# A change to a kernel

A Trainium2 kernel in Tile. Each change is traced through the code before it is run; then its result is given, and at the end why.

## The inputs

From the reference program:

~~~python
D_MODEL = 1024
BATCH = 1
SEQ = 512
DEPTH = 1
A_HEADS = 8
A_GROUPS = 2
A_HPG = A_HEADS // A_GROUPS
HEAD_DIM = 64
A_WIDTH = A_HEADS * HEAD_DIM
KV_WIDTH = A_GROUPS * HEAD_DIM
CMP_BLOCK = 32
CMP_STRIDE = 16
CMP_HIDDEN = 128
SLC_BLOCK = 64
SLC_TOP_N = 16
WINDOW = 512
Q_BLOCK = 128
ROPE_THETA = 10000.0
FORCE_SCORE = 1e30
B_HEADS = 4
B_KDIM = 128
B_VDIM = 128
B_FWIDTH = B_HEADS * B_KDIM
B_WIDTH = B_HEADS * B_VDIM
CHUNK = 64
NORM_EPS = 1e-5
IN_SPLITS = (A_WIDTH,
             6 * KV_WIDTH,
             A_HEADS * 3,
             A_WIDTH,
             B_FWIDTH,
             B_FWIDTH,
             B_WIDTH,
             B_WIDTH,
             D_MODEL,
             D_MODEL)
IN_WIDTH = sum(IN_SPLITS)
SPLIT_POINTS = tuple(int(v) for v in np.cumsum(IN_SPLITS)[:-1])
kernel_name = "nsa_hgrn2_gated_parallel_deepnorm"
_drawn_inputs = setup_inputs
def setup_inputs(seed: int = 0) -> dict:
    key = jax.random.key(seed)
    ks = jax.random.split(key, 20)
    beta = (8 * DEPTH) ** -0.25
    nrm = lambda k, shape, s: jax.random.normal(k, shape, jnp.float32) * s
    return {
        "x": nrm(ks[0], (BATCH, SEQ, D_MODEL), 1.0),
        "w_in": nrm(ks[1], (DEPTH, D_MODEL, IN_WIDTH), D_MODEL ** -0.5),
        "b_in": nrm(ks[2], (DEPTH, IN_WIDTH), 0.01),
        "pe_cmp_k": nrm(ks[3], (DEPTH, CMP_BLOCK, HEAD_DIM), 0.1),
        "w_cmp_k1": nrm(ks[4], (DEPTH, CMP_BLOCK * HEAD_DIM, CMP_HIDDEN), (CMP_BLOCK * HEAD_DIM) ** -0.5),
        "w_cmp_k2": nrm(ks[5], (DEPTH, CMP_HIDDEN, HEAD_DIM), CMP_HIDDEN ** -0.5),
        "pe_cmp_v": nrm(ks[6], (DEPTH, CMP_BLOCK, HEAD_DIM), 0.1),
        "w_cmp_v1": nrm(ks[7], (DEPTH, CMP_BLOCK * HEAD_DIM, CMP_HIDDEN), (CMP_BLOCK * HEAD_DIM) ** -0.5),
        "w_cmp_v2": nrm(ks[8], (DEPTH, CMP_HIDDEN, HEAD_DIM), CMP_HIDDEN ** -0.5),
        "hgrn_lb_logits": nrm(ks[9], (DEPTH + 1, B_FWIDTH), 0.1),
        "hgrn_norm_g": 1.0 + nrm(ks[10], (DEPTH, B_WIDTH), 0.01),
        "w_branch_a": nrm(ks[11], (DEPTH, A_WIDTH, D_MODEL), beta * A_WIDTH ** -0.5),
        "w_branch_b": nrm(ks[12], (DEPTH, B_WIDTH, D_MODEL), beta * B_WIDTH ** -0.5),
        "w_out": nrm(ks[13], (DEPTH, D_MODEL, D_MODEL), beta * D_MODEL ** -0.5),
        "ln_g": 1.0 + nrm(ks[14], (DEPTH, D_MODEL), 0.01),
        "ln_b": nrm(ks[15], (DEPTH, D_MODEL), 0.01),
    }
def setup_inputs(seed=0):
    import zlib
    import numpy as np
    out = dict(_drawn_inputs(seed))
    spreads = {}
    factors = {'b_in': 8.0,
     'pe_cmp_k': 8.0,
     'w_cmp_k1': 8.0,
     'w_cmp_k2': 8.0,
     'pe_cmp_v': 8.0,
     'w_cmp_v1': 5.123,
     'w_cmp_v2': 4.009,
     'hgrn_lb_logits': 8.0,
     'hgrn_norm_g': 8.0,
     'w_branch_a': 2.974,
     'ln_g': 5.75,
     'ln_b': 5.727}
    for name, (base, spread) in spreads.items():
        noise = np.random.default_rng([zlib.crc32(name.encode()), seed]).standard_normal(out[name].shape)
        drawn = base * np.exp(spread * noise) if base else spread * noise
        out[name] = __import__('jax').numpy.asarray(drawn.astype(out[name].dtype))
    for name, factor in factors.items():
        out[name] = (out[name] * factor).astype(out[name].dtype)
    return out
~~~

## The kernel

This version passes the check below. Parts that the changes do not touch are left out, as marked.

~~~python
from contextlib import ExitStack
import numpy as np
import concourse.bass as bass
import concourse.tile as tile
from concourse import mybir
from concourse._compat import with_exitstack
F32 = mybir.dt.float32
F32R = mybir.dt.float32r
I32 = mybir.dt.int32
AF = mybir.ActivationFunctionType
ALU = mybir.AluOpType
AX = mybir.AxisListType
S = 512
DM = 1024
P = 128
KT = DM // P
# ... lines 17 to 23 stand in the diff
    0, 512, 1280, 1304, 1816, 2328, 2840, 3352, 3864, 4888)
C_END = 5912
_COLS = {"kcmp": C_KV, "vcmp": C_KV + 128, "kslc": C_KV + 256, "v0": C_KV + 384,
         "kwin": C_KV + 512, "v1": C_KV + 640}
# ... lines 28 to 34 stand in the diff
NB = 4 + len(M_TILES)
NV, PV = 256 + 24, 320
BRANCH = [("b", 0), ("b", 2), ("b", 4), ("a", 0), ("a", 2), ("b", 6), ("a", 4), ("a", 6)]
def _columns(name):
# ... lines 39 to 42 left out
O_LB = NB
O_NG = O_LB + 8
O_PEK = O_NG + 4
O_PEV = O_PEK + 16
# ... lines 47 to 57 stand in the diff
        for run in list(self.runs):
            if run[1] <= self.now:
                wait = next(run[0], None)
                if wait is None:
                    self.runs.remove(run)
                else:
                    run[1] = self.now + wait
        for work in self.late:
# ... lines 66 to 71 stand in the diff
@with_exitstack
def layer_kernel(ctx: ExitStack, tc: tile.TileContext, xT, xn, w0, wi, wf, wv, small, brow, consts,
                 w1, w2, wbr, wout, lng, lnb, out):
    nc = tc.nc
    V, A, G = nc.vector, nc.scalar, nc.gpsimd
    class T:
        @staticmethod
        def matmul(*a, **k):
            return tc.keep_in_program_order(nc.tensor.matmul(*a, **k))
        @staticmethod
        def transpose(*a, **k):
            return tc.keep_in_program_order(nc.tensor.transpose(*a, **k))
    def dma(o, i):
# ... lines 85 to 92 stand in the diff
    pst = ctx.enter_context(tc.tile_pool(name="pst", bufs=2, space=bass.MemoryType.PSUM))
    pso = ctx.enter_context(tc.tile_pool(name="pso", bufs=2, space=bass.MemoryType.PSUM))
# ... lines 95 to 101 stand in the diff
        return pa.tile([P, 512], F32, name="pa", tag="pa")
    def PS():
        return pss.tile([P, 512], F32, name="pss", tag="pss")
    def PT():
        return pst.tile([P, 512], F32, name="pst", tag="pst")
    def PO():
        return pso.tile([P, 512], F32, name="pso", tag="pso")
    def dma_act(o, i):
        tc.keep_in_program_order(A.dma_start(o, i))
    def act_set(name):
        return tc.keep_in_program_order(A.preload_act_table_set(name)).ins
    def split2(src, dst_hi, dst_lo):
        A.copy(dst_hi, src)
        V.tensor_tensor(dst_lo, src, dst_hi.bitcast(F32), ALU.subtract)
    first = T2(), T2()
    halves = slice(0, 256), slice(256, 512)
    for n in halves:
        dma(first[0][:, n], xT[:, 0, n])
        dma_act(first[1][:, n], w0[0][:, n])
# ... lines 121 to 123 left out
    warm = PO()
    for _ in range(7):
        T.matmul(warm[:, 0:128], zero, zero, start=True, stop=True)
    sml = cst.tile([P, O_END], F32, name="sml")
    con = cst.tile([P, K_SM], F32, name="con")
    xh, xl = [], []
    fps = [PO(), PO(), PS(), PS()]
    for kt in range(KT):
        xr, wr = first if kt == 0 else (T2(), T2())
        if kt:
            dma(xr, xT[:, kt])
            dma(wr, w0[kt])
        if kt == 4:
            dma(sml, small)
        h, l, wh, wl = T2(dt=F32R), T2(dt=F32R), T2(dt=F32R), T2(dt=F32R)
        xh.append(h)
        xl.append(l)
        if kt == 0:
            for n in halves:
                A.copy(h[:, n], xr[:, n])
                tc.keep_in_program_order(V.tensor_copy(wh[:, n], wr[:, n]))
                tc.keep_in_program_order(V.tensor_tensor(l[:, n], xr[:, n], h[:, n].bitcast(F32), ALU.subtract))
                tc.keep_in_program_order(V.tensor_tensor(wl[:, n], wr[:, n], wh[:, n].bitcast(F32), ALU.subtract))
            for i, j in ((0, 0), (1, 0), (0, 1), (1, 1)):
                for a, b in ((wh, h), (wh, l), (wl, h)):
                    for m in (2 * j, 2 * j + 1):
                        T.matmul(fps[m][:, halves[i]], a[:, 128 * m:128 * m + 128], b[:, halves[i]],
                                 start=i == 0 and a is wh and b is h, stop=False)
# ... lines 152 to 161 left out
    raws, parts = {}, {}
    def load(i):
        if i < len(order) and i not in raws:
            raws[i] = strm.tile([P, 1024], F32, name="wraw", tag="wraw")
            dma(raws[i], wf[i] if i < len(M_TILES) else wbr[i - len(M_TILES)])
    def split(i):
        if i < len(order) and i not in parts:
            hi = strm.tile([P, 1024], F32R, name="whi", tag="whi")
            lo = strm.tile([P, 1024], F32R, name="wlo", tag="wlo")
            split2(raws[i], hi, lo)
            parts[i] = hi, lo
    for i in range(3):
        load(i)
    smask, cosT, sinT, amask = [T2() for _ in range(4)]
    dma(con, consts[:, 0:K_SM])
    for i, t in enumerate((smask, cosT, sinT, amask)):
        dma(t, consts[:, K_SM + 512 * i:K_SM + 512 * i + 512])
    ident = con[:, K_ID:K_ID + 128]
# ... lines 180 to 184 left out
    ones = cst.tile([P, 32], F32, name="ones")
    G.memset(ones, 1.0 / 128.0)
    hbias = cst.tile([P, NB], F32, name="hbias")
    epst = cst.tile([P, 1], F32, name="epst")
    G.memset(epst, EPS)
    V.tensor_scalar(hbias, sml[:, 0:NB], 0.5, None, ALU.mult)
    attn_sb = [T2() for _ in range(4)]
    for t in attn_sb:
        G.memset(t, 0.0)
    kcB = cst.tile([P, 32], F32, name="kcB")
    vv = cst.tile([P, 4, 2, 256], F32R, name="vv")
    asum = cst.tile([P, 4, 512], F32, name="asum")
    vcB = cst.tile([P, 128], F32, name="vcB")
    split(0)
    sig_f = []
    for m in range(4):
        s = T2()
        A.activation(s, fps[m], AF.Sigmoid, bias=bias(m))
        sig_f.append(s)
    split(1)
    weave = _Weave()
    def proj(name):
        i = M_INDEX[name]
        load(i + 3)
        split(i + 2)
        hi, lo = parts[i]
        ps = PA()
        for kt in range(KT):
            if kt % 2 == 0:
                weave.tick()
            c = slice(128 * kt, 128 * kt + 128)
# ... lines 216 to 274 stand in the diff
        ps = PA()
        for kt in range(KT):
            if kt % 2 == 0:
                weave.tick()
            T.matmul(ps, xh[kt][:, c], wis[kt][0], start=kt == 0, stop=False)
            T.matmul(ps, xh[kt][:, c], wis[kt][1], start=False, stop=False)
            T.matmul(ps, xl[kt][:, c], wis[kt][0], start=False, stop=kt == KT - 1)
        v = T2()
        tc.keep_in_program_order(V.tensor_tensor(v, ps, bri, ALU.add))
        vi.append(v)
    vtail = []
    def split_vtail():
        for k in range(2):
            raw, hi, lo = T2(NV), T2(NV, F32R), T2(NV, F32R)
            dma(raw, wv[k])
            split2(raw, hi, lo)
            vtail.append((hi, lo))
    def proj_v():
        i = M_INDEX["v0"]
        load(i + 3)
        split(i + 2)
        load(i + 4)
        for tt in range(4):
            c = slice(128 * tt, 128 * tt + 128)
            ps = PA()
            for kt in range(KT):
                if kt % 4 == 0:
                    weave.tick()
                if kt < 6:
                    n = slice(PV * (kt % 3), PV * (kt % 3) + NV)
                    hi, lo = (t[:, n] for t in parts[i + kt // 3])
                else:
                    hi, lo = vtail[kt - 6]
                T.matmul(ps[:, 0:NV], xh[kt][:, c], hi, start=kt == 0, stop=False)
                T.matmul(ps[:, 0:NV], xh[kt][:, c], lo, start=False, stop=False)
                T.matmul(ps[:, 0:NV], xl[kt][:, c], hi, start=False, stop=kt == KT - 1)
            v = T2(NV)
            tc.keep_in_program_order(V.tensor_tensor(v, ps[:, 0:NV], brv, ALU.add))
            vd = vv[:, tt].rearrange("p b (g c) -> p b g c", c=64)
            v4 = v[:, 0:256].rearrange("p (b g c) -> p b g c", b=2, c=64)
            split2(v4, vd[:, :, 0:4:3], vd[:, :, 1:3])
            G.tensor_copy(gat[:, tt], v[:, 256:NV])
            vts.append(vv[:, tt])
        gates()
        split(i + 3)
    def silu_tile(name):
        ps, m = proj(name)
        s, dst = T2(), T2()
        A.activation(s, ps, AF.Sigmoid, bias=bias(m))
        V.scalar_tensor_tensor(dst, ps, bias(m), s, ALU.add, ALU.mult)
        return dst
    def evac(name):
        ps, m = proj(name)
        r = T2()
        A.activation(r, ps, AF.Identity, bias=bias(m))
# ... lines 330 to 333 left out
        ps = PT()
# ... lines 335 to 354 left out
    def hgrn(h):
# ... lines 356 to 365 left out
        eb, e1, e2 = T2(), T2(), T2()
# ... lines 367 to 388 left out
        ps = transpose4(e2, 3)
# ... lines 390 to 394 left out
        at = attn_sb[h]
# ... lines 396 to 405 left out
        st = T2()
# ... lines 407 to 424 left out
    def hgrn_norm():
        while len(osq) < 4:
            yield 1
        yield D["n0"]
        pm = PS()
# ... lines 430 to 432 left out
        V.tensor_scalar(rs, pm, EPS, None, ALU.add)
        yield D["n1"]
# ... lines 435 to 438 left out
        exps.append(act_set("exp_and_others"))
        rms = []
        for h in range(4):
            rms.append(T2())
            for b in range(4):
                dma(rms[h][32 * b:32 * b + 32], rs[32 * h:32 * h + 32])
            yield 3
        yield D["n2"] - 9
        for h in range(4):
            while "zb%d" % h not in zs:
                yield 1
            o = osq[h][0]
            G.tensor_tensor(o, o, rms[h], ALU.mult)
# ... lines 452 to 454 left out
            split2(o, *ob[h])
            yield 1
    def cmp_hidden(a, de):
        tt = T2()
        for g in range(2):
            for r in range(2):
                dma(tt[64 * r:64 * r + 64, 256 * g:256 * g + 256],
# ... lines 462 to 464 left out
        for t in mvv:
            G.memset(t[:, :, :, 31], 0.0)
        yield D["c0"]
        pe = sml[:, (O_PEK, O_PEV)[a]:(O_PEK, O_PEV)[a] + 16]
        ttv = tt.rearrange("p (g n e) -> p g n e", g=2, e=8)
        for jh in range(2):
            V.tensor_tensor(mvv[jh][:, :, :, 0:31], ttv[:, :, jh:jh + 31].rearrange("p g n e -> p e g n"),
                            pe[:, 8 * jh:8 * jh + 8].unsqueeze(2).unsqueeze(3).to_broadcast([P, 8, 2, 31]),
                            ALU.add)
        mvs[a] = mv
    mvs, ready = [None, None], set()
    def cmp_kv():
# ... lines 477 to 482 stand in the diff
                T.matmul(hp[64 * a:64 * a + 64, 0:128], mvs[a][j // 8][:, 64 * (j % 8):64 * (j % 8) + 64],
                         w1s[a][j // 4][:, 128 * (j % 4):128 * (j % 4) + 128], start=j == 0, stop=j == 15)
            if j == 7:
                yield 1
        he, hs = T2(128), T2(128)
        A.activation(he, hp[:, 0:128], AF.Exp, scale=-1.0)
        V.tensor_scalar(he, he, 1.0, None, ALU.add)
# ... lines 490 to 495 stand in the diff
        V.tensor_copy(hT[:, 0:64], ps[:, 0:64])
# ... lines 497 to 502 stand in the diff
            T.matmul(ps[:, 64 + 64 * g:128 + 64 * g], hT[:, 64 + 128 * g:192 + 128 * g], w2s[:, 128:192],
                     start=False, stop=g == 1)
        for g in range(2):
            V.tensor_copy(kcB[64 * g:64 * g + 64], ps[64 * g:64 * g + 64, 32 * g:32 * g + 32])
        A.copy(vcB, ps[:, 64:192])
        ready.add("cmp")
    gat = cst.tile([P, 4, 24], F32, name="gat")
    gv = gat.rearrange("p i (h b) -> p i h b", b=3)
    def gates():
        gflat = gat.rearrange("p i c -> p (i c)")
        A.activation(gflat, gflat, AF.Exp, scale=-1.0)
        V.tensor_scalar(gflat, gflat, 1.0, 2.0, ALU.add, ALU.mult)
        V.reciprocal(gflat, gflat)
        V.tensor_tensor(gv[:, :, :, 0], gv[:, :, :, 0], rvalid.unsqueeze(2).to_broadcast([P, 4, 8]), ALU.mult)
        ready.add("gates")
    def rope(raw):
        rot, r = T2(), T2()
        for b in range(4):
            dma(rot[32 * b:32 * b + 32], raw[32 * (b ^ 1):32 * (b ^ 1) + 32])
        V.tensor_tensor(r, raw, cosT, ALU.mult)
        return r, rot
    KH = cst.tile([P, 2, 512], F32R, name="kh")
    KL = cst.tile([P, 2, 512], F32R, name="kl")
    def keys(br, raw):
        r, rot = rope(raw)
        yield D["r0"]
        V.tensor_tensor(rot, rot, sinT, ALU.mult)
        V.tensor_tensor(r, r, rot, ALU.add)
        split2(r, KH[:, br], KL[:, br])
        ready.add("keys%d" % br)
    QAB = {}
    def queries(m, q):
        r, rot = rope(q)
        yield D["r0"]
        V.tensor_tensor(rot, rot, sinT, ALU.mult)
        V.tensor_tensor(r, r, rot, ALU.add)
        QAB[m] = T2(dt=F32R), T2(dt=F32R)
# ... lines 540 to 547 stand in the diff
                gs = slice(64 * g, 64 * g + 64)
                T.matmul(pg[g][32 * m:32 * m + 32], kcB[gs], qraw[m][gs], start=True, stop=True)
        sT = T2(), T2()
        A.copy(sT[0], pg[0])
        V.tensor_copy(sT[1], pg[1])
        yield D["p2"]
# ... lines 554 to 559 stand in the diff
        V.tensor_tensor(s.rearrange("p (i m n) -> p i m n", i=4, n=32),
                        ps.rearrange("p (i m n) -> p i m n", i=4, n=32),
                        cmask.unsqueeze(2).to_broadcast([P, 4, 4, 32]), ALU.add)
        mx = SM(16, "mx")
        V.tensor_reduce(mx, s3, AX.X, ALU.max)
        V.tensor_tensor(s3, s3, mx.unsqueeze(2).to_broadcast([P, 16, 32]), ALU.subtract)
        A.activation(s, s, AF.Exp, scale=0.125)
        yield D["p0"]
        while "gates" not in ready:
            yield 1
        V.tensor_reduce(mx, s3, AX.X, ALU.add)
        V.reciprocal(mx, mx)
        mxm = mx.rearrange("p (i m) -> p i m", i=4)
# ... lines 573 to 649 stand in the diff
                rows = slice(32 * m, 32 * m + 32)
                T.matmul(pc[m][64 * g:64 * g + 64], vcB[rows, 64 * g:64 * g + 64], PTc[g][rows],
# ... lines 652 to 747 stand in the diff
                yield 1
            r = asum[:, m]
            V.tensor_tensor(r, r, zs["za%d" % m], ALU.mult)
            oa[m] = T2(dt=F32R), T2(dt=F32R)
            split2(r, *oa[m])
            yield 1
    oa = [None] * 4
    vi, vts, wis = [], [], []
    bri, brv = T2(), T2(NV)
# ... lines 757 to 772 stand in the diff
            dma(w1s[a][j], w1[a, :, 512 * j:512 * j + 512])
    nat = act_set("natural_log_exp_and_others")
    with tc.issue_after(nat):
        lower_bounds()
        for h in range(4):
            k, lf = T2(), T2()
            fg = sig_f[h]
            V.tensor_scalar(fg, fg, oml[:, h:h + 1], lb[:, h:h + 1], ALU.mult, ALU.add)
            V.tensor_scalar(k, fg, -1.0, 1.0, ALU.mult, ALU.add)
            A.activation(lf, fg, AF.Ln)
            klf[h] = k, lf
    exps.append(act_set("exp_and_others"))
    def cmp_tile(a, name):
        ps, m = proj(name)
# ... lines 787 to 789 left out
        weave.start(cmp_hidden(a, de))
    qraw = []
    def q_tile(m):
        qraw.append(evac("q%d" % m))
        weave.start(queries(m, qraw[m]))
    for t in range(4):
        weave.start(hgrn(t), D["h0"])
        proj_i(t)
    for name in SEQ:
        if name[1:] == "cmp":
            cmp_tile("kv".index(name[0]), name)
            if name[0] == "v":
                weave.start(cmp_kv())
            continue
        if name[0] == "k":
            weave.start(keys(int(name == "kwin"), evac(name)))
            continue
        if name[0] == "q":
            m = int(name[1])
            if m == 0:
                split_vtail()
            q_tile(m)
            if m == 1:
# ... lines 813 to 825 stand in the diff
            A.activation(t, ps, AF.Tanh, bias=hbias[:, m:m + 1], scale=0.5)
        V.scalar_tensor_tensor(z, t, 1.0, z, ALU.add, ALU.mult)
        zs[name] = z
    wo, woraw = [], {}
    def load_out(kt):
        if 0 <= kt < 8:
            woraw[kt] = [T2(), T2()]
            for hf in range(2):
                dma(woraw[kt][hf], wout[kt, :, 512 * hf:512 * hf + 512])
    def minus_mean(src, scale=1.0):
        s = SM(2, "rsum")
        for hf in range(2):
            A.activation(src[hf], src[hf], AF.Identity, scale=scale, accum_out=s[:, hf:hf + 1])
        nm = SM(1, "nm")
        V.tensor_scalar(nm, s[:, 0:1], s[:, 1:2], -1.0 / DM, ALU.add, ALU.mult)
        return nm
# ... lines 842 to 844 left out
    def split_out(kt):
        hl = [(T2(dt=F32R), T2(dt=F32R)) for _ in range(2)]
        nm = wmean[kt]
        for raw, (hi, lo) in zip(woraw[kt], hl):
            A.activation(hi, raw, AF.Identity, bias=nm)
            V.scalar_tensor_tensor(lo, raw, nm, hi.bitcast(F32), ALU.add, ALU.subtract)
        wo.append(hl)
# ... lines 852 to 855 left out
            split_out(n)
        if 0 <= n + 1 < 8:
            mean_out(n + 1)
    gm = {}
# ... lines 860 to 866 stand in the diff
            out_ahead(2 * i + "ab".index(c) - 16)
    y, rb = [], {}
    lg, lbn = [T2(), T2()], [T2(), T2()]
    for n, (mix, m0) in enumerate(BRANCH):
        i = len(M_TILES) + n
        load(i + 3)
        split(i + 2)
        hi, lo = parts[i]
        if mix == "a" and m0 == 0:
            weave.drain()
        for m in (m0, m0 + 1):
            ps = (PA, PS)[m % 2]()
            for kt in range(4):
                if kt % 2 == 0:
                    weave.tick()
                o4 = (oa if mix == "a" else ob)[kt]
                c = slice(512 * (m - m0) + 128 * kt, 512 * (m - m0) + 128 * kt + 128)
                T.matmul(ps, hi[:, c], o4[0], start=kt == 0, stop=False)
                T.matmul(ps, hi[:, c], o4[1], start=False, stop=False)
                T.matmul(ps, lo[:, c], o4[0], start=False, stop=kt == 3)
            r = T2()
            V.scalar_tensor_tensor(r, gm["g%s%d" % (mix, m)], 1.0, ps, ALU.add, ALU.mult)
            if mix == "b":
                rb[m] = r
            else:
                V.tensor_tensor(r, r, rb[m], ALU.add)
                hl = T2(dt=F32R), T2(dt=F32R)
                split2(r, *hl)
                y.append(hl)
        out_ahead(n)
    for hf in range(2):
        n = slice(512 * hf, 512 * hf + 512)
# ... lines 899 to 905 stand in the diff
        nm = minus_mean(res[tt], ALPHA)
        for hf in range(2):
            A.activation(res[tt][hf], res[tt][hf], AF.Identity, bias=nm)
    eye, r2h, r2l = T2(128, F32R), T2(256, F32R), T2(256, F32R)
    rlast = res[3][1][:, 256:512]
    V.tensor_copy(eye, ident)
    A.activation(r2h, rlast, AF.Identity, scale=2.0)
    V.scalar_tensor_tensor(r2l, rlast, 2.0, r2h.bitcast(F32), ALU.mult, ALU.subtract)
    def outputs(ps, tt, hf, a, b):
        c = slice(128 * tt, 128 * tt + 128)
        for kt in range(8):
            hi, lo = wo[kt][hf]
            T.matmul(ps, y[kt][0][:, c], hi[:, a:b], start=kt == 0, stop=False)
            T.matmul(ps, y[kt][0][:, c], lo[:, a:b], start=False, stop=False)
            T.matmul(ps, y[kt][1][:, c], hi[:, a:b], start=False, stop=kt == 7)
            yield kt
    for tt in range(3):
        bst = SM(12, "bst")
        xr = res[tt]
        bank = (PT, PO, PA)[tt]
        pso_ = bank(), bank()
        runs = [outputs(pso_[hf], tt, hf, 0, 512) for hf in range(2)]
        if tt == 0:
            for _ in zip(*runs):
                pass
        for hf in range(2):
            for _ in runs[hf]:
                pass
            V.scalar_tensor_tensor(xr[hf], pso_[hf], 0.5, xr[hf], ALU.mult, ALU.add)
            V.bn_stats(bst[:, 6 * hf:6 * hf + 6], xr[hf])
            V.tensor_tensor(xr[hf], xr[hf], lg[hf], ALU.mult)
        ag = SM(2, "ag")
        V.bn_aggr(ag, bst[:, 0:12])
        rs = SM(1, "rs")
        with tc.issue_after(nat):
            A.activation(rs, ag[:, 1:2], AF.Sqrt, bias=epst)
        V.reciprocal(rs, rs)
        for hf in range(2):
            V.scalar_tensor_tensor(xr[hf], xr[hf], rs[:, 0:1], lbn[hf], ALU.mult, ALU.add)
            dma(out[128 * tt:128 * tt + 128, 512 * hf:512 * hf + 512], xr[hf])
    xr, ss, junk = res[3], SM(4, "ss"), T2()
    for u, (hf, a, b) in enumerate(((0, 0, 512), (1, 0, 256))):
        ps = PS()[:, 0:b - a]
        for _ in outputs(ps, 3, hf, a, b):
            pass
        V.scalar_tensor_tensor(xr[hf][:, a:b], ps, 0.5, xr[hf][:, a:b], ALU.mult, ALU.add)
        A.activation(junk[:, 0:b - a], xr[hf][:, a:b], AF.Square, accum_out=ss[:, u:u + 1])
        V.tensor_tensor(xr[hf][:, a:b], xr[hf][:, a:b], lg[hf][:, a:b], ALU.mult)
    V.tensor_scalar(ss[:, 0:1], ss[:, 0:1], 1.0 / DM, EPS, ALU.mult, ALU.add)
    V.scalar_tensor_tensor(ss[:, 1:2], ss[:, 1:2], 1.0 / DM, ss[:, 0:1], ALU.mult, ALU.add)
    ps = PT()[:, 0:256]
    run = outputs(ps, 3, 1, 256, 512)
    next(run)
    T.matmul(ps, eye, r2h, start=False, stop=False)
    T.matmul(ps, eye, r2l, start=False, stop=False)
    for _ in run:
# ... lines 962 to 967 left out
    for hf, a, b, store in ((0, 0, 512, dma), (1, 0, 256, dma_act), (1, 256, 512, dma)):
# ... lines 969 to 988 left out
def kernel(**inputs):
    import concourse.bacc as _bacc
    from concourse.bass_utils import run_bass_kernel_spmd as _run
# ... lines 992 to 995 left out
    w0 = np.ascontiguousarray(w[:, C_F:C_F + 512].reshape(8, 128, 512))
    wi = np.ascontiguousarray(w[:, C_I:C_I + 512].reshape(8, 128, 512))
    wf = np.zeros((len(M_TILES), 128, 8, 128), f32)
# ... lines 999 to 1001 left out
    for m, name in enumerate(M_TILES):
        c = _columns(name)
        wf[m] = w[:, c].reshape(8, 128, 128).transpose(1, 0, 2)
# ... lines 1005 to 1007 left out
    for j in range(2):
        t = wf[M_INDEX["v%d" % j]].reshape(128, 1024)
# ... lines 1010 to 1018 left out
    w1 = np.stack([a[n][0].reshape(16, 128, 128).transpose(1, 0, 2).reshape(128, 2048)
                   for n in ("w_cmp_k1", "w_cmp_v1")])
    w2 = np.concatenate([a["w_cmp_k2"][0], a["w_cmp_k2"][0], a["w_cmp_v2"][0]], axis=1)
    wb = np.stack([a["w_branch_a"][0].reshape(2, 4, 64, 1024).transpose(1, 0, 2, 3).reshape(512, 1024),
                   a["w_branch_b"][0]]).reshape(2, 4, 128, 8, 128)
    wbr = np.stack([np.concatenate([wb["ab".index(c), :, :, m + j].transpose(1, 0, 2).reshape(128, 512)
                                    for j in range(2)], axis=1) for c, m in BRANCH])
    arrays_in = dict(
        xT=xT, xn=x, w0=w0, wi=wi,
# ... lines 1028 to 1034 stand in the diff
        arrays["in_%s_dram" % name] = v
        args.append(nc.dram_tensor("in_%s_dram" % name, v.shape, mybir.dt.from_np(v.dtype),
                                   kind="ExternalInput").ap())
    args.append(nc.dram_tensor("out_0_dram", (S, DM), F32, kind="ExternalOutput").ap())
# ... lines 1039 to 1042 left out
~~~

## The check

Each version is built for the chip and then run in the instruction-level simulator with its race detector on. The run must end, and the outputs must be finite and agree with the reference within bounds. A version can fail by a data race, a semaphore race, a deadlock, NaN or inf, wrong values, a read of memory that it has not written, or a refusal by the build. The simulator fills memory that was never written with NaN and refuses most reads of bytes that still belong to an earlier tile. Tile gives a tile its slot at its first write; tiles of one tag take their slots in the order in which the code first writes them, while other ready work may be reordered; a deadlock over slots is found when the kernel is built.

## Change 1, to the kernel above

~~~diff
--- before.py
+++ after.py
@@ -17,7 +17,6 @@
 NEG = -1.0e30
 ALPHA = 2.0 ** 0.25
 EPS = 1e-5
-ROWS, LAST = "ga1", "gb2"
 AHEAD = 1
 FIRST = 2.0 ** -64
 C_Q, C_KV, C_G, C_ZA, C_QB, C_F, C_I, C_ZB, C_GA, C_GB = (
@@ -28,7 +27,7 @@
 for _n, _c, _k in (("qb", C_QB, 4), ("q", C_Q, 4), ("zb", C_ZB, 4), ("za", C_ZA, 4),
                    ("ga", C_GA, 8), ("gb", C_GB, 8)):
     _COLS.update({"%s%d" % (_n, _i): _c + 128 * _i for _i in range(_k)})
-SEQ = "kcmp vcmp kslc kwin q0 q1 v zb0 q2 zb1 q3 zb2 zb3 za0 za1 za2 za3".split()
+SEQ = "kslc q0 kwin q1 v q2 q3 kcmp vcmp zb0 zb1 zb2 zb3 za0 za1 za2 za3".split()
 M_TILES = ("qb0 qb1 qb2 qb3 " + " ".join(SEQ).replace(" v ", " v0 v1 ") + " "
            "ga0 gb0 ga1 gb1 ga2 gb2 ga3 gb3 ga4 gb4 ga5 gb5 ga6 gb6 ga7 gb7").split()
 M_INDEX = {n: i for i, n in enumerate(M_TILES)}
@@ -47,11 +46,11 @@
 O_END = O_PEV + 16
 K_ID, K_TRI, K_CM, K_RV, K_SM, K_COS, K_SIN, K_MASK, K_END = (
     0, 128, 256, 384, 388, 900, 1412, 1924, 2436)
-D = dict(h0=8, h2=4, h3=6, h4=2, h5=8, h6=4, n0=3, n1=2, n2=9, c0=1, c1=6, c2=7, c3=7,
-         r0=5, p0=4, p1=9, p2=1, b0=2, a0=3, a1=0, a3=1, a4=1, a5=1, s0=15, s2=0, s3=1, a6=1, v0=2, v1=3, v2=2, v3=3, w0=2, w1=1, w2=2, w3=4, a7=2, a8=1)
+D = dict(h0=8, h2=4, h3=6, h4=2, h5=8, h6=4, n0=3, n1=2, n2=9, c0=1, c1=6, c2=7, c3=7, r0=5, p0=4, p1=9, p2=1,
+         s0=10, s2=0, s3=1, v0=10, v1=10, v2=9, v3=11, e0=4, e1=3, t0=2, t1=4, t2=3, t3=1, t4=2, a5=1)
 class _Weave:
     def __init__(self):
-        self.now, self.runs, self.late, self.edge = 0, [], [], 0
+        self.now, self.runs, self.late, self.held = 0, [], [], 0
     def start(self, chain, delay=0):
         self.runs.append([chain, self.now + delay])
     def tick(self):
@@ -66,6 +65,10 @@
             work()
         self.late.clear()
         self.now += 1
+    def claim(self, ticks):
+        while self.now < self.held:
+            yield 1
+        self.held = self.now + ticks
     def drain(self):
         while self.runs:
             self.tick()
@@ -85,8 +88,10 @@
         tc.keep_in_program_order(nc.sync.dma_start(o, i))
     cst = ctx.enter_context(tc.tile_pool(name="cst", bufs=1))
     strm = ctx.enter_context(tc.tile_pool(name="strm", bufs=3))
-    t2 = ctx.enter_context(tc.tile_pool(name="t2", bufs=63))
-    t4 = ctx.enter_context(tc.tile_pool(name="t4", bufs=4))
+    t2 = ctx.enter_context(tc.tile_pool(name="t2", bufs=57))
+    t4 = ctx.enter_context(tc.tile_pool(name="t4", bufs=3))
+    big = ctx.enter_context(tc.tile_pool(name="big", bufs=1))
+    turn = ctx.enter_context(tc.tile_pool(name="turn", bufs=1))
     sm = ctx.enter_context(tc.tile_pool(name="sm", bufs=8))
     pa = ctx.enter_context(tc.tile_pool(name="pa", bufs=2, space=bass.MemoryType.PSUM))
     pss = ctx.enter_context(tc.tile_pool(name="pss", bufs=2, space=bass.MemoryType.PSUM))
@@ -95,7 +100,11 @@
     def T2(n=512, dt=F32):
         return t2.tile([P, n], dt, name="t2", tag="t2")
     def T4():
-        return t4.tile([P, 2, 512], F32R, name="t4", tag="t4")
+        return t4.tile([P, 1024], F32R, name="t4", tag="t4")
+    def BIG():
+        return big.tile([P, 4096], F32, name="big", tag="big")
+    def TURN():
+        return turn.tile([P, 4096], F32R, name="turn", tag="turn")
     def SM(n, name):
         return sm.tile([P, n], F32, name="sm_" + name, tag="sm")
     def PA():
@@ -216,59 +225,6 @@
             T.matmul(ps, hi[:, c], xh[kt], start=kt == 0, stop=False)
             T.matmul(ps, hi[:, c], xl[kt], start=False, stop=False)
             T.matmul(ps, lo[:, c], xh[kt], start=False, stop=kt == KT - 1)
-        return ps, 4 + i
-    LOWER, UPPER, FULL = slice(0, 64), slice(64, 128), slice(0, 128)
-    narrow, half = [False], {}
-    ORDER = mybir.DependencyInfo(mybir.DependencyClass.Sync, mybir.DependencyReason.DATA)
-    def hand_over(*last):
-        step = tc.keep_in_program_order(G.nop()).ins
-        for m in last:
-            tc.add_manual_dep(step, m.ins.name, ORDER, reason="last product in the rows before")
-        return step
-    def take(step, m):
-        tc.add_manual_dep(m.ins, step.name, ORDER, reason="one bank, other rows of the array")
-    def proj_any(name):
-        return (proj, proj_rows)[M_INDEX[ROWS] <= M_INDEX[name] <= M_INDEX[LAST]](name)
-    def product(ps, i, kt, x, r, start, stop):
-        w, b = parts[i][x == 2], (xh, xl)[x == 1]
-        return T.matmul(ps, w[r, 128 * kt:128 * kt + 128], b[kt][r], start=start, stop=stop)
-    def products3(ps, i, kt):
-        for x in range(3):
-            product(ps, i, kt, x, FULL, kt == 0 and x == 0, kt == KT - 1 and x == 2)
-    def proj_rows(name):
-        i = M_INDEX[name]
-        load(i + 3)
-        split(i + 2)
-        if i not in half:
-            half[i] = PA()
-            for kt in range(4):
-                if kt % 2 == 0:
-                    weave.tick()
-                products3(half[i], i, kt)
-            narrow[0] = True
-        ps = half.pop(i)
-        weave.edge = weave.now
-        if i == M_INDEX[LAST]:
-            narrow[0] = False
-            for kt in range(4, KT):
-                if kt % 2 == 0:
-                    weave.tick()
-                products3(ps, i, kt)
-            return ps, 4 + i
-        weave.tick()
-        nxt = half[i + 1] = PA()
-        for q in range(8):
-            if q == 4:
-                step = hand_over(one, two)
-            if q in (2, 4, 6):
-                weave.tick()
-            lo, up = (LOWER, UPPER) if q < 4 else (UPPER, LOWER)
-            for x in range(3):
-                one = product(ps, i, 4 + q % 4, x, lo, False, q == 7 and x == 2)
-                two = product(nxt, i + 1, q % 4, x, up, q == 0 and x == 0, False)
-                if q == 4 and x == 0:
-                    take(step, one)
-                    take(step, two)
         return ps, 4 + i
     def proj_i(tt):
         c = slice(128 * tt, 128 * tt + 128)
@@ -477,6 +433,7 @@
         yield D["c1"]
         while None in mvs:
             yield 1
+        yield from weave.claim(5)
         hp = PS()
         for j in range(16):
             for a in range(2):
@@ -490,6 +447,7 @@
         V.reciprocal(he, he)
         V.tensor_tensor(hs, hp[:, 0:128], he, ALU.mult)
         yield D["c2"]
+        yield from weave.claim(2)
         ps = PT()
         T.transpose(ps[:, 0:128], hs, ident)
         hT = T2()
@@ -497,6 +455,7 @@
         V.tensor_copy(hT[:, 64:320].rearrange("p (g r n) -> p g r n", g=2, r=4),
                       ps[:, 64:128].rearrange("p (g n) -> p g n", g=2).unsqueeze(2).to_broadcast([P, 2, 4, 32]))
         yield D["c3"]
+        yield from weave.claim(2)
         ps = PT()
         T.matmul(ps[:, 0:64], w2s[:, 0:128], hT[:, 0:64], start=True, stop=False)
         for g in range(2):
@@ -540,8 +499,9 @@
         split2(r, *QAB[m])
     PTc = {}
     def cmp_scores():
-        while "cmp" not in ready:
-            yield 1
+        while "cmp" not in ready or len(qraw) < 4:
+            yield 1
+        yield from weave.claim(2)
         pg = PS(), PS()
         for m in range(4):
             for g in range(2):
@@ -554,6 +514,7 @@
         for g in range(2):
             weave.start(cmp_probs(g, sT[g]), 2 * g)
     def cmp_probs(g, src):
+        yield from weave.claim(2)
         ps = transpose4(src)
         s = T2()
         s3 = s.rearrange("p (x n) -> p x n", n=32)
@@ -573,77 +534,118 @@
         V.tensor_tensor(mxm, mxm, gv[:, :, 4 * g:4 * g + 4, 0], ALU.mult)
         V.tensor_tensor(s3, s3, mx.unsqueeze(2).to_broadcast([P, 16, 32]), ALU.mult)
         yield D["p1"]
+        yield from weave.claim(2)
         ps = transpose4(s)
         PTc[g] = T2()
         A.copy(PTc[g], ps)
     units = [(i, brs) for i in range(3, -1, -1) for brs in (((0,), (1,)) if i >= 2 else ((0, 1),))]
-    probs, pv_at = {}, [0]
-    slot, alone = [-1, 0], [False]
-    def visit(i):
-        if weave.now != slot[0]:
-            if narrow[0]:
-                if (weave.now - weave.edge) % D["w%d" % i]:
-                    return False
-            elif weave.now < slot[1]:
-                return False
-        slot[:] = weave.now, weave.now + D["v%d" % i]
-        return True
+    turned, spent, finished, accs = [0], [0], [0], {}
+    blocks = []
     def attn_scores():
-        while not {"keys0", "keys1", "gates"} <= ready or len(QAB) < 4:
-            yield 1
+        blocks.append(BIG())
         for u, (i, brs) in enumerate(units):
             n, nb = 128 * (i + 1), len(brs)
-            mn, den, ts = SM(8 * nb, "mn"), SM(8 * nb, "dn"), ([], [])
-            for ms in ((0, 1), (2, 3)) if u == 0 else ((0,), (1,), (2,), (3,)):
-                while u - pv_at[0] > 1 + (ms[0] == 0) or not visit(i):
+            for ms in ((0, 1, 2, 3),) if i == 0 else ((0, 1), (2, 3)):
+                while not {"keys%d" % b for b in brs} <= ready or not set(ms) <= set(QAB):
                     yield 1
-                dsts, alone[0] = {}, u > 0
+                yield from weave.claim(D["e0"])
+                nm = len(ms)
+                mn, den, ts = SM(2 * nm * nb, "mn"), SM(2 * nm * nb, "dn"), {}
+                dsts = {}
                 for z, m in enumerate(ms):
-                    if i or z == 0:
-                        pg = (PS(), PS()) if z == 0 else (PT(), PT())
+                    if i or z % 2 == 0:
+                        pg = (PS(), PS()) if z < nm // 2 else (PT(), PT())
                     qh, ql = (t[:, 128 * i:128 * i + 128] for t in QAB[m])
                     for s, (q, k) in enumerate(((qh, KH), (qh, KL), (ql, KH))):
                         for ab in range(2):
                             r = slice(64 * ab, 64 * ab + 64)
-                            d = dsts[m, ab] = pg[ab][:, 256 * z * (i == 0):][:, 0:nb * n]
+                            d = dsts[m, ab] = pg[ab][:, 256 * (z % 2) * (i == 0):][:, 0:nb * n]
                             if nb == 1:
                                 kk = k[r, brs[0], 0:n]
                             else:
                                 d, kk = d.rearrange("p (b k) -> p b k", b=2), k[r, :, 0:n]
                             T.matmul(d, q[r], kk, start=s == 0, stop=s == 2)
                 def masked(ms=ms, dsts=dsts, mn=mn, den=den, ts=ts, n=n, nb=nb):
-                    for m in ms:
+                    for z, m in enumerate(ms):
                         for ab in range(2):
-                            p = T2()
+                            p = ts[m, ab] = T2()
                             for x in range(nb):
-                                c, h = slice(n * x, n * x + n), 4 * nb * ab + nb * m + x
+                                c, h = slice(n * x, n * x + n), (ab * len(ms) + z) * nb + x
                                 V.tensor_tensor_reduce(out=p[:, c], in0=dsts[m, ab][:, c], in1=amask[:, 512 - n:512],
                                                        op0=ALU.add, op1=ALU.min, scale=-0.125, scalar=3.0e38,
                                                        accum_out=mn[:, h:h + 1])
                                 A.activation(p[:, c], p[:, c], AF.Exp, bias=mn[:, h:h + 1], scale=-1.0,
                                              accum_out=den[:, h:h + 1])
-                            ts[ab].append(p)
                 weave.late.append(masked)
-                yield D["a6"] * len(ms)
-            yield D["a0"]
-            V.reciprocal(den, den)
-            den3 = den.rearrange("p (h b) -> p h b", b=nb)
-            V.tensor_tensor(den3, den3, gv[:, i, :, 1 + brs[0]:1 + brs[0] + nb], ALU.mult)
+                weave.start(soften(u, ms, ts, den), D["e1"])
+                yield D["v%d" % i]
+    def soften(u, ms, ts, den):
+        i, brs = units[u]
+        n, nb, nm = 128 * (i + 1), len(brs), len(ms)
+        while "gates" not in ready:
+            yield 1
+        V.reciprocal(den, den)
+        den4 = den.rearrange("p (g m b) -> p g m b", g=2, m=nm)
+        gate = gv[:, i, :, 1 + brs[0]:1 + brs[0] + nb].rearrange("p (g m) b -> p g m b", g=2)
+        V.tensor_tensor(den4, den4, gate[:, :, ms[0]:ms[0] + nm], ALU.mult)
+        for ab in range(2):
+            for z, m in enumerate(ms):
+                for x in range(nb):
+                    c, h = slice(n * x, n * x + n), (ab * nm + z) * nb + x
+                    if z % 2:
+                        A.mul(ts[m, ab][:, c], ts[m, ab][:, c], den[:, h:h + 1])
+                    else:
+                        V.tensor_scalar(ts[m, ab][:, c], ts[m, ab][:, c], den[:, h:h + 1], None, ALU.mult)
+        yield D["t0"]
+        while turned[0] < u:
+            yield 1
+        nst = nb * (i + 1)
+        view = blocks[0].rearrange("p (c h s) -> p c h s", h=8, s=32)
+        for ab in range(2):
+            for m in ms:
+                V.transpose(view[:, 0:4 * nst, 4 * ab + m], ts[m, ab][:, 0:128 * nst].rearrange("p (c s) -> p c s", s=32))
+        if ms[-1] == 3:
+            yield D["t3"]
+            while spent[0] < u:
+                yield 1
+            w = TURN()
+            to = w.bitcast(F32)[:, 0:1024 * nst].rearrange("p (c a x) -> p c a x", a=4, x=256)
+            of = blocks[0][:, 0:1024 * nst].rearrange("p (c b x) -> p c b x", b=4, x=256)
+            for a in range(4):
+                for b in range(4):
+                    dma(to[32 * b:32 * b + 32, :, a], of[32 * a:32 * a + 32, :, b])
+            turned[0] = u + 1
+            yield D["t1"]
+            for st in range(nst):
+                weave.start(values(u, st, w[:, 1024 * st:1024 * st + 1024]), D["t4"] * st)
+    def values(u, st, wf):
+        i, brs = units[u]
+        br, j = brs[st // (i + 1)], st % (i + 1)
+        hi = T4()
+        split2(wf.bitcast(F32), hi, wf)
+        yield D["t2"]
+        if (br, j) == (0, 0):
+            accs[i] = PO(), PO()
+        for ab in range(2):
+            for k, t in enumerate((hi, wf)):
+                T.matmul(accs[i][ab], vts[j][:, br, 128 * ab:128 * ab + 128],
+                         t.rearrange("p (a g x) -> p a g x", a=4, g=2)[:, :, ab],
+                         start=(br, j) == (0, 0) and k == 0, stop=(br, j) == (1, i) and k == 1)
+        if st == (i + 1) * len(brs) - 1:
+            spent[0] += 1
+        if (br, j) == (1, i):
+            acc, o = accs[i], T2()
             for ab in range(2):
-                for m in range(4):
-                    for x in range(nb):
-                        c, k = slice(n * x, n * x + n), slice(4 * nb * ab + nb * m + x, 4 * nb * ab + nb * m + x + 1)
-                        if m % 2:
-                            A.mul(ts[ab][m][:, c], ts[ab][m][:, c], den[:, k])
-                        else:
-                            V.tensor_scalar(ts[ab][m][:, c], ts[ab][m][:, c], den[:, k], None, ALU.mult)
-                probs[u, ab] = ts[ab]
-    def attn_values():
+                own, other = slice(64 * ab, 64 * ab + 64), slice(64 - 64 * ab, 128 - 64 * ab)
+                A.copy(o[own], acc[ab][other])
+                V.tensor_tensor(o[own], o[own], acc[ab][own], ALU.add)
+            dst = asum[:, :, 128 * i:128 * i + 128].rearrange("p m (a s) -> p a m s", a=4)
+            V.tensor_tensor(dst, dst, o.rearrange("p (a m s) -> p a m s", a=4, m=4), ALU.add)
+            finished[0] += 1
+    def attn_sum():
         while len(PTc) < 2:
             yield 1
-        for _ in range(6):
-            if weave.now != slot[0] or not alone[0]:
-                yield 1
+        yield from weave.claim(3)
         pc = [PO(), PO(), PT(), PT()]
         for g in range(2):
             for m in range(4):
@@ -652,96 +654,8 @@
                          start=True, stop=True)
         for m in (2, 3, 0, 1):
             (A.copy, V.tensor_copy)[m % 2](asum[:, m], pc[m])
-        yield 1
-        accs, prev, owed, flip = {}, [], [], [0]
-        def operands(it, ab, k, r):
-            i, br, j, pts = it
-            return accs[i][ab], vts[j][r, br, 128 * ab:128 * ab + 128], pts[k][r, ab]
-        def bank(it):
-            if it[1:3] == (0, 0):
-                accs[it[0]] = PO(), PO()
-            return it[1:3] == (0, 0), it[1:3] == (1, it[0])
-        def whole(it):
-            begin, end = bank(it)
-            for ab in range(2):
-                for k in range(2):
-                    T.matmul(*operands(it, ab, k, FULL), start=begin and k == 0, stop=end and k == 1)
-            finish(it)
-        def row_half(it, q, step=None):
-            begin, end = (bank(it)[0], False) if step is None else (False, it[1:3] == (1, it[0]))
-            for k in range(2):
-                ms = []
-                for ab in range(2):
-                    ms.append(T.matmul(*operands(it, ab, k, UPPER if q ^ ab else LOWER), start=begin and k == 0,
-                                       stop=end and k == 1))
-                    if step and k == 0:
-                        take(step, ms[-1])
-            return ms
-        def first(it):
-            owed.append((it, 1 - flip[0], hand_over(*row_half(it, flip[0]))))
-            flip[0] ^= 1
-        def second():
-            row_half(*owed[0])
-            finish(owed.pop()[0])
-        def finish(it):
-            i, br, j, pts = it
-            if (br, j) == (1, i):
-                acc, o = accs[i], T2()
-                for ab in range(2):
-                    own, other = slice(64 * ab, 64 * ab + 64), slice(64 - 64 * ab, 128 - 64 * ab)
-                    A.copy(o[own], acc[ab][other])
-                    V.tensor_tensor(o[own], o[own], acc[ab][own], ALU.add)
-                dst = asum[:, :, 128 * i:128 * i + 128]
-                V.tensor_tensor(dst, dst, o.rearrange("p (m q) -> p m q", m=4), ALU.add)
-        for u, (i, brs) in enumerate(units):
-            n = 128 * (i + 1)
-            while (u, 1) not in probs or len(vts) < 4:
-                yield 1
-            yield D["a1"]
-            steps = [(x, j) for x in range(len(brs)) for j in range(i + 1)]
-            for at in (steps,) if i == 0 and not narrow[0] else [[s] for s in steps]:
-                while not visit(i):
-                    yield 1
-                done = []
-                for x, j in at:
-                    k = slice(n * x + 128 * j, n * x + 128 * j + 128)
-                    pq = (PS(), PS()) if done else (PT(), PT())
-                    for ab in range(2):
-                        for m in range(4):
-                            o = 256 * ab + 64 * m
-                            for h in range(2):
-                                r = slice(64 * h, 64 * h + 64)
-                                T.transpose(pq[h][:, o:o + 64], probs[u, ab][m][r, k], ident[r, r])
-                    done.append((x, j, pq))
-                if at[-1] == steps[-1]:
-                    pv_at[0] = u + 1
-                if owed:
-                    second()
-                while prev and not narrow[0]:
-                    whole(prev.pop(0))
-                for x, j, pq in done:
-                    pts = T4(), T4()
-                    for h in range(2):
-                        split2(pq[h].rearrange("p (z q) -> p z q", q=64),
-                               *(t.rearrange("p b (m h q) -> p (b m) h q", m=4, h=2)[:, :, h] for t in pts))
-                    prev.append((i, brs[x], j, pts))
-                    if narrow[0]:
-                        yield D["a7"]
-                        if owed:
-                            second()
-                        if len(prev) > 1 and narrow[0]:
-                            first(prev.pop(0))
-                    else:
-                        yield D["a3"]
-                        if len(at) > 1 and x == 0:
-                            whole(prev.pop(0))
-            if not narrow[0]:
-                yield D["a4"]
-                while owed or prev:
-                    second() if owed else whole(prev.pop(0))
-        while owed or prev:
-            yield 1
-            second() if owed else whole(prev.pop(0))
+        while finished[0] < 4:
+            yield 1
         yield D["a5"]
         for m in range(4):
             while "za%d" % m not in zs:
@@ -757,16 +671,18 @@
     dma(bri, brow[:, 0:512].to_broadcast([P, 512]))
     dma(brv, brow[:, 512:512 + NV].to_broadcast([P, NV]))
     qs = []
+    wish = TURN()
     for m in range(4):
-        his = T4()
+        his = wish[:, 1024 * m:1024 * m + 1024]
         for kt in (2 * m, 2 * m + 1):
-            raw, hi, lo = T2(), his[:, kt % 2], T2(dt=F32R)
+            raw, hi, lo = T2(), his[:, 512 * (kt % 2):512 * (kt % 2) + 512], T2(dt=F32R)
             dma(raw, wi[kt])
             split2(raw, hi, lo)
             wis.append((hi, lo))
         qs.append(silu_tile("qb%d" % m))
     w2s = T2(192)
-    w1s = [[T2() for _ in range(4)] for _ in range(2)]
+    w1b = BIG()
+    w1s = [[w1b[:, 2048 * a + 512 * j:2048 * a + 512 * j + 512] for j in range(4)] for a in range(2)]
     dma(w2s, w2)
     for a in range(2):
         for j in range(4):
@@ -813,13 +729,13 @@
                 weave.start(hgrn_norm(), D["s2"])
             if m == 3:
                 weave.start(cmp_scores(), D["s3"])
-                weave.start(attn_scores(), D["s0"])
-                weave.start(attn_values())
+                weave.start(attn_sum())
             continue
         if name == "v":
+            weave.start(attn_scores(), D["s0"])
             proj_v()
             continue
-        ps, m = proj_any(name)
+        ps, m = proj(name)
         z, t = T2(), T2()
         A.activation(z, ps, AF.Identity, bias=bias(m))
         with tc.issue_after(exps[-1]):
@@ -860,7 +776,7 @@
     for i in range(8):
         for c in "ab":
             name = "g%s%d" % (c, i)
-            ps, m = proj_any(name)
+            ps, m = proj(name)
             gm[name] = T2()
             with tc.issue_after(exps[-1]):
                 A.activation(gm[name], ps, AF.Tanh, bias=hbias[:, m:m + 1], scale=0.5)
@@ -899,7 +815,8 @@
         dma(lg[hf], lng[:, n].to_broadcast([P, 512]))
         dma(lbn[hf], lnb[:, n].to_broadcast([P, 512]))
     nat = act_set("sqrt_and_others")
-    res = [[T2(), T2()] for _ in range(4)]
+    resb = BIG()
+    res = [[resb[:, 1024 * tt + 512 * hf:1024 * tt + 512 * hf + 512] for hf in range(2)] for tt in range(4)]
     for tt in range(4):
         for hf in range(2):
             dma(res[tt][hf], xn[128 * tt:128 * tt + 128, 512 * hf:512 * hf + 512])
@@ -1028,7 +945,7 @@
         wf=wf.reshape(len(M_TILES), 128, 1024), wv=wv[6:], small=small, brow=brow, consts=_constants(),
         w1=w1, w2=w2, wbr=wbr, wout=a["w_out"][0].reshape(8, 128, 1024),
         lng=a["ln_g"][0:1], lnb=a["ln_b"][0:1])
-    nc = _bacc.Bacc("TRN2", target_bir_lowering=False, num_devices=1)
+    nc = _bacc.Bacc("TRN2", target_bir_lowering=False, num_devices=1, dynamic_dma_scratch_size=1024)
     arrays, args = {}, []
     for name, v in arrays_in.items():
         v = np.ascontiguousarray(v)
~~~

### Trace

1. The hunks in order.
- Constants: `ROWS, LAST` removed; `SEQ` reordered so `kcmp vcmp` follow `q3`; new delays in `D`; `_Weave.claim` added, with `held` in place of `edge`.
- Pools: t2 63→57, t4 4→3 (still 4096 B each); new `big` and `turn`, one 16384 B slot each.
- `proj_rows` and its helpers removed, so every projection that went through `proj_any` is `proj`.
- Claims in `cmp_kv`, `cmp_scores`, `cmp_probs`.
- Attention rewritten as `attn_scores`, `soften`, `values`, `attn_sum`; tags t2, sm, pss, pst, pso, t4, big, turn, and the constant tile `asum`.
- `wish` from turn, `w1b` from big; `attn_scores` starts at `v`, `attn_sum` after `q3`; `resb` from big; DMA scratch 1024.

2. Space.
- t2 57·2048 = 116736, t4 12288, big 16384, turn 16384, strm 9·4096 = 36864: 198656 B.
- Printed constants: vv 8192, asum 8192, KH and KL 8192, con 1552, sml 86·4 = 344, vcB 512, gat 384, hbias 168, kcB 128, ones 128, epst 4: 27796. sm 8·64 = 512. Sum 226964.
- The Trainium skill gives 224 KiB active per partition, 229376 B; less 1024 of scratch, 228352. At most 1388 B remain for the unprinted small tiles. The old sum was 182272 + 28308 = 210580 against about 212,800, so those tiles were at most about 2,200 B. The lines that settle it are left out; printed lines show no overflow.

3. Layout of the new transposes. Do the 32×32 blocks and the DMAs make a full transpose? `V.transpose(view[:, 0:4 * nst, 4 * ab + m], ...)` puts query s, key 128·st+32b+k of partition group a at partition 32a+k, block column 4·st+b. `dma(to[32 * b:..., :, a], of[32 * a:..., :, b])` moves it to partition 32b+k, column (st, a, h, s). The skill states the Vector transpose acts on 32×32 blocks only, which is what is used. The right operand `"p (a g x) -> p a g x"` at `[:, :, ab]` has 4·128 = 512 columns, one bank. The final view `"p m (a s) -> p a m s"` matches `o` as (a m s). At i=0, nb=2, nst=2, `st // (i + 1)` picks the branch. The layout closes.

4. Ticks, taking now=0 at `v`. `proj_v` ticks 0–7, q2 8–11, q3 12–15, kcmp 16–19, vcmp 20–23, zb0 24–27, zb1 28–31.
- `attn_scores` runs at 10 for heads (0,1); `soften` at 13, writing `blocks` at 15.
- Resumed at 21, it finds QAB[3] absent: `queries(3)` sits later in `runs` and fills it during tick 21. It goes at 22. `soften` at 25, transposes at 27, `TURN` DMAs at 28, values chains started at 29, first run at 30, products at 33, 35, 37, 39 or one tick sooner for st>0.
- st=1 starts with 29+2=31, so its products fall at 34; st=2 at 36, st=3 at 38, where `spent[0] += 1`.

5. Does `blocks` sharing one big slot with `w1b` form a cycle? `blocks` is first written by the trace at 15, while `w1b` is read in `cmp_kv`, started at 24, with c1=6: products at 30 and, after `if j == 7: yield 1`, 31. The transposes wait for the slot, and the sync DMAs of tick 28 wait behind them. The TensorE order is kept, and the first product needing `TURN` is at 33, after 31. Weights for zb0 and zb1 were loaded before 28, so no printed wait of the tick-31 products leads back to `blocks`. No cycle appears here.

6. `TURN` reuse. `wish` is read only by its own `split2` and by `proj_i`, finished before `kslc`. For u=1, `while spent[0] < u` keeps the new tile after the products of u=0. In-place `split2(wf.bitcast(F32), hi, wf)` reads before it overwrites the same elements. Closed.

7. When does unit 1 end? `yield D["v3"]`=11 from 22 gives 33; `cmp_kv` claimed 5 at 30, so `held`=35 and the scores run at 35, the next pair at 46. `soften` 49, transposes 51, DMAs 52, values chains started 53. st=0 runs at 54, products at 57; st=3 has 53+6=59, products at 62. There (br, j) is (1, 3) and the code runs `V.tensor_tensor(dst, dst, o..., ALU.add)` on `asum[:, :, 384:512]`.

8. Who wrote those bytes by tick 62? The printed writers of `asum` are that add, the later `r` multiply, and `(A.copy, V.tensor_copy)[m % 2](asum[:, m], pc[m])` in `attn_sum`, which sits behind `while len(PTc) < 2`. No printed line clears it; the memsets seen are for `attn_sb`, `ones`, `epst` and the mv tiles.

9. When is PTc full?
- `cmp_kv` after 31: c2=7 gives 38, held until 39 by the claim at 35; c3=7 gives 46, where `attn_scores`, earlier in `runs`, claims 4, so 50. `"cmp"` is set at 50.
- `cmp_scores` is earlier in the list: it sees this at 51, meets `held`=52, runs at 52; p2=1 gives 53, and `cmp_probs(0)` starts for 53, first run 54.
- p0=4 gives 58, p1=9 gives 67, then its claim and `PTc[0]`; the second head is about two ticks later. `attn_sum` copies near 70.
- Even with every claim free: 38, 45, 46, 47, first run 48, 52, 61 for head 0, and 63 or later for head 1. That is still past 62.

10. Can something else hold `values` back for PTc? Its only conditions are delays and the `spent`/`turned` counters; `finished[0] < 4` is waited on inside `attn_sum` after the copies. The old `attn_values` had `while len(PTc) < 2` and the copies in front of all accumulation; that order left with the removed block. Tile derives dependencies from traced order, so the add of tick 62 precedes the copies: it reads bytes with no writer, and the copies then overwrite the sum.

11. PSUM at that point: is there a cycle on pso? `accs[3]` is finished at 62; `accs[2]` is first needed after scores at 57 and 66, `soften` 69, products near 77. `attn_sum` takes its two PO near 70, in the gap, so no deadlock follows.

12. Forecast. The add into `asum[:, :, 384:512]` before its first write is met on every schedule, as trace order fixes it. The memory is NaN-filled and unwritten, so the read is what shows first; wrong sums after the overwrite come later. The unseen constants of step 2 stay a smaller risk.

Verdict before the run: it reads memory that it has not written, or goes out of bounds (chance of passing: 7 in 100).

### Result

The version read memory that it had not written, or went out of bounds.

~~~text
RuntimeError: Attempt to read data for sbuf tensor asum_347 (id: 73) accessed memory that's uninitialized
~~~

## Trying a fix

Steps 7 to 10 found it: the uninitialized `asum_347` is the constant tile `asum`, read by the add in `values` before the copies in `attn_sum`. A repair needs a defined start and an order-free sum; delaying that add would keep pso slots which `attn_sum` itself needs.

~~~diff
--- before.py
+++ after.py
@@ -204,4 +204,5 @@
     vv = cst.tile([P, 4, 2, 256], F32R, name="vv")
     asum = cst.tile([P, 4, 512], F32, name="asum")
+    G.memset(asum, 0.0)
     vcB = cst.tile([P, 128], F32, name="vcB")
     split(0)
@@ -654,5 +655,5 @@
                          start=True, stop=True)
         for m in (2, 3, 0, 1):
-            (A.copy, V.tensor_copy)[m % 2](asum[:, m], pc[m])
+            V.tensor_tensor(asum[:, m], asum[:, m], pc[m], ALU.add)
         while finished[0] < 4:
             yield 1
~~~

The memset writes all of `asum` before any add, and the compressed branch now joins the sum instead of replacing it, so either order gives the same terms. Each new add has one PSUM input. No tile or byte is added, and the pso order of step 11 stays. The build already accepted the slots; what remains is a fault in the later units that the early stop hid. Chance of passing: 83 in 100.

The patched version passed the check.

The run confirms that the start value and the order-free sum are enough; the patched version was not run on a chip. The patch cures the fault: all terms stay in `asum`. It gives up the two-engine split of the four copies from `pc`. "delaying that add would keep pso slots" is false: the add into `dst` reads `o`, so it could wait after both evacuations from `acc`. Hence an order-free sum is one repair, not something that every repair needs.

## Why change 1 failed

The deciding rule, that unwritten memory may as a rule not be read, is the checker's. A chip would be harmed too, by the code's order: the later full-width copies overwrite block 3's sum, so its selected and window terms are lost. Before the change, the wait and the copies stood ahead of every accumulation in `attn_values`.

The trace in hindsight. The forecast was right, by the true cause: step 8, with the trace order of steps 9 and 10. Step 4's "values chains started at 29" is false: `t1=4` gives 32, with products at 36, 37, 39 and 41. Hence step 5's "at 33" is 36, and step 7's "started 53", "57" and "62" are 56, 60 and 65. Step 9's "67, then its claim" meets a claim held to 71; `PTc` fills at 71 and 73, and the copies come at 75, not "near 70". Its free-claim "63 or later" is 62. With every claim free, the copies and the add would both fall at 63, the copies first, so "still past 62" is false as a proof: the claims put the add first. Step 11's "57 and 66", "69" and "near 77" are 58, 67, 70 and 81. The order add before copies survives. Step 10's "only conditions" is too narrow: `attn_scores` also waits for keys, queries and its claim, and `soften` for the gates, but none of these waits for `PTc`. Step 2 rested on left-out tiles; the patched version, with the same pools, settles space and slot cycles.

To carry over. When accumulation is released from the wait that guarded its initial copy, compare the earliest accumulate with that copy in traced order. Check also whether the later copy overwrites what was already summed.
